# A change to a kernel

A Trainium2 kernel in Tile. Each change is traced through the code before it is run; then its result is given, and at the end why.

## The inputs

From the reference program:

~~~python
D_MODEL = 2048
BATCH = 1
SEQ = 512
DEPTH = 2
HEAD_DIM = 128
N_HEADS_NA = 6
N_HEADS_DIL = 6
N_HEADS_MEM = 4
W_NA = N_HEADS_NA * HEAD_DIM
W_DIL = N_HEADS_DIL * HEAD_DIM
W_MEM = N_HEADS_MEM * HEAD_DIM
MIX_WIDTH = W_NA + W_DIL + W_MEM
IN_SPLITS = (W_NA,) * 4 + (W_DIL,) * 4 + (W_MEM,) * 2
IN_COLS = sum(IN_SPLITS)
N_MEM = 256
GRID_W = 64
NA_WIN_ROWS = 8
NA_WIN_COLS = 16
NA_QCOL_BLOCK = 16
NA_KCOL_BLOCK = 32
DIL_CONFIGS = ((128, 1), (512, 4), (2048, 16))
ROPE_THETA = 10000.0
EPS = 1e-6
NEG = -1e30
SCALE = HEAD_DIM ** -0.5
kernel_name = "hybrid_natten_dilated_memory_encoder"
_drawn_inputs = setup_inputs
def setup_inputs(seed: int = 0) -> dict:
    key = jax.random.key(seed)
    ks = jax.random.split(key, 10)
    f32 = jnp.float32
    x = jax.random.normal(ks[0], (BATCH, SEQ, D_MODEL), f32)
    mem = jax.random.normal(ks[1], (BATCH, N_MEM, D_MODEL), f32)
    norm_g = 1.0 + 0.02 * jax.random.normal(ks[2], (DEPTH, D_MODEL), f32)
    w_in = jax.random.normal(ks[3], (DEPTH, D_MODEL, IN_COLS), f32) * D_MODEL ** -0.5
    na_rpb = 0.02 * jax.random.normal(ks[4], (DEPTH, N_HEADS_NA, 2 * NA_WIN_ROWS - 1, 2 * NA_WIN_COLS - 1), f32)
    mem_norm_g = 1.0 + 0.02 * jax.random.normal(ks[5], (D_MODEL,), f32)
    w_mem_kv = jax.random.normal(ks[6], (DEPTH, D_MODEL, 2 * W_MEM), f32) * D_MODEL ** -0.5
    w_out = jax.random.normal(ks[7], (DEPTH, MIX_WIDTH, D_MODEL), f32) * MIX_WIDTH ** -0.5
    final_g = 1.0 + 0.02 * jax.random.normal(ks[8], (D_MODEL,), f32)
    return {"x": x, "mem": mem, "norm_g": norm_g, "w_in": w_in, "na_rpb": na_rpb,
            "mem_norm_g": mem_norm_g, "w_mem_kv": w_mem_kv, "w_out": w_out, "final_g": final_g}
def setup_inputs(seed=0):
    import zlib
    import numpy as np
    out = dict(_drawn_inputs(seed))
    spreads = {}
    factors = {'norm_g': 8.0, 'na_rpb': 8.0, 'mem_norm_g': 8.0, 'final_g': 2.864}
    for name, (base, spread) in spreads.items():
        noise = np.random.default_rng([zlib.crc32(name.encode()), seed]).standard_normal(out[name].shape)
        drawn = base * np.exp(spread * noise) if base else spread * noise
        out[name] = __import__('jax').numpy.asarray(drawn.astype(out[name].dtype))
    for name, factor in factors.items():
        out[name] = (out[name] * factor).astype(out[name].dtype)
    return out
~~~

## The kernel

This version passes the check below.

~~~python
import math
from contextlib import ExitStack
import concourse.bass as bass
import concourse.tile as tile
from concourse import mybir
from concourse.masks import make_identity
from concourse._compat import with_exitstack
F32 = mybir.dt.float32
F32R = mybir.dt.float32r
I32 = mybir.dt.int32
BF16 = mybir.dt.bfloat16
AF = mybir.ActivationFunctionType
ALU = mybir.AluOpType
AX = mybir.AxisListType
PSUM = bass.MemoryType.PSUM
DRAM = bass.MemoryType.DRAM
P = 128
T = 512
D = 2048
KO = D // P
NL = 2
H_NA, H_DL, H_M = 6, 6, 4
NMEM = 256
SCALE = P ** -0.5
EPS = 1e-6
NEG = -1e30
ROWS = 8
W_HALF = 1024
W_BUFS = 4
AHEAD = 3
U_BUFS = 66
QK_PAIRS = 3
PAIRS = 4
TWO = {(s, h): QK_PAIRS for s, n in (("naq", 6), ("dlq", 6)) for h in range(n)}
TWO |= {("g", j): QK_PAIRS if j == 0 else PAIRS for j in range(0, 14, 2)}
PLAIN = 2
LAST = 2
WARM = 13
NA_TIMES = (7.0, 1.2, 3.0)
DIL_TIMES = (11.0, 1.3, 4.0)
MEM_TIMES = (4.0, 0.7, 3.5)
FIRST_LOADS = (0, 3, 2, 2, 2, 2, 2, 2)
SEQ = (
    [("v", 0)]
    + [("mv", 0)]
    + [("mk", h) for h in range(H_M)]
    + [("mq", h) for h in range(H_M)]
    + [(s, h) for h in range(4) for s in ("naq", "nak")]
    + [("v", 1)]
    + [(s, h) for h in range(4, 6) for s in ("naq", "nak")]
    + [(s, h) for h in range(2) for s in ("dlq", "dlk")]
    + [("v", 2)]
    + [(s, h) for h in range(2, 6) for s in ("dlq", "dlk")]
    + [("g", j) for j in range(16)]
    + [("o", j) for j in range(16)]
)
WPOS = {}
for _key in SEQ:
    WPOS[_key] = sum(4 if s in ("v", "mv") else 1 for s, _ in SEQ[:len(WPOS)])
MIX = [("m", h) for h in range(H_M)] + [("na", h) for h in range(H_NA)] + [("dl", h) for h in range(H_DL)]
NA_KB = [(0, 2), (0, 3), (1, 4), (2, 4)]
NA_COL = [0, 8, 24, 32]
NA_WIN = [128, 64, 64, 0]
NA_MASK = [0, 1, 1, 2]
NA_W = 256
@with_exitstack
def hybrid_kernel(ctx: ExitStack, tc: tile.TileContext, xT, memT, gains, rpbw, wts, cs_tab, dil_tab, na_tab, outT):
    nc = tc.nc
    cpool = ctx.enter_context(tc.tile_pool(name="cpool", bufs=1))
    sb = ctx.enter_context(tc.tile_pool(name="sb", bufs=2))
    ps = ctx.enter_context(tc.tile_pool(name="ps", bufs=1, space=PSUM))
    dpool = ctx.enter_context(tc.tile_pool(name="dpool", bufs=1, space=DRAM))
    uid = [0]
    def nm(s):
        uid[0] += 1
        return f"{s}_{uid[0]}"
    def f32t(tag, bufs, n=T):
        return sb.tile([P, n], F32, tag=tag, bufs=bufs, name=nm(tag))
    def f32rt(tag, bufs, n=T):
        return sb.tile([P, n], F32R, tag=tag, bufs=bufs, name=nm(tag))
    def u32():
        return f32t("u", U_BUFS)
    def u32r():
        return f32rt("u", U_BUFS)
    def tmp(n=T):
        return sb.tile([P, T], F32, tag="tmp", bufs=4, name=nm("tmp"))[:, :n]
    def x_tile(n):
        tag = ("p", "p", "p", "p", "pth", "pth", "ptl", "ptl")[n % 8]
        return f32t(tag, 4 if tag == "p" else 2)
    def acc_bank():
        return ps.tile([P, T], F32, tag="acc", bufs=4, name=nm("acc"))
    def sc_bank():
        return ps.tile([P, T], F32, tag="sc", bufs=3, name=nm("sc"))
    def stat():
        return sb.tile([P, 1], F32, tag="stat", bufs=24, name=nm("stat"))
    ones = cpool.tile([P, P], F32, tag="ones", name="ones")
    nc.gpsimd.memset(ones, 1.0)
    warm = cpool.tile([P, 1], F32, tag="warm", name="warm")
    eps = cpool.tile([P, 1], F32, tag="eps", name="eps")
    nc.gpsimd.memset(eps, EPS)
    x0 = x_tile(0)
    nc.scalar.dma_start(out=x0, in_=xT[0])
    g_sb = cpool.tile([P, 4 * KO], F32, tag="g_sb", name="g_sb")
    nc.scalar.dma_start(out=g_sb, in_=gains)
    ident = cpool.tile([P, P], F32, tag="ident", name="ident")
    make_identity(nc, ident)
    nc.scalar.activation(warm, ones[:, 0:1], AF.Exp)
    dil_sb = cpool.tile([P, 7 * P], F32, tag="dil_sb", name="dil_sb")
    rstd = cpool.tile([P, T], F32, tag="rstd", name="rstd")
    rstd_tok = cpool.tile([P, 4], F32, tag="rstd_tok", name="rstd_tok")
    rstd_m = cpool.tile([P, NMEM], F32, tag="rstd_m", name="rstd_m")
    rstd_mtok = cpool.tile([P, 2], F32, tag="rstd_mtok", name="rstd_mtok")
    ssq = cpool.tile([P, T], F32, tag="ssq", name="ssq")
    bank = sc_bank()
    for _ in range(WARM):
        nc.tensor.matmul(bank[:, :P], lhsT=ones, rhs=ones, start=True, stop=True)
    xs = dpool.tile([KO, P, T], F32, tag="xs", name="xs")
    ys = dpool.tile([KO, P, T], F32, tag="ys", name="ys")
    stream = []
    for layer in range(NL):
        at = 0
        twos = dict(TWO)
        twos.update({("o", j): PAIRS for j in range(PLAIN, KO if layer + 1 < NL else KO - LAST, 2)})
        second = False
        for key in SEQ:
            tiles = 4 if key[0] in ("v", "mv") else 1
            if second:
                second = False
            elif key in twos:
                two = {"at": at, "ns": twos[key]}
                stream += [(layer, key, part) for part in (
                    (at, 1), ("a", two), (at + 1, 1), ("b", two), ("s2 s4", two), ("s1 s3", two))]
                second = True
            else:
                stream += [(layer, key, (at + i // 2, i % 2)) for i in range(2 * tiles)]
            at += tiles
    ready = []
    used = [0]
    def load_half(layer, at, half, pieces, between):
        raw, hi, lo = f32t("wr", W_BUFS, W_HALF), f32rt("wh", W_BUFS, W_HALF), f32rt("wl", W_BUFS, W_HALF)
        n = W_HALF // pieces
        for c in range(0, W_HALF, n):
            nc.sync.dma_start(out=raw[:, c:c + n], in_=wts[layer, at, :, half * W_HALF + c:half * W_HALF + c + n])
            if c == 0:
                between()
            split(raw[:, c:c + n], hi[:, c:c + n], lo[:, c:c + n])
        return hi, lo
    def next_half(layer, key):
        n = used[0]
        assert stream[n][:2] == (layer, key)
        while len(ready) < min(n + 1 + AHEAD, len(stream)):
            m = len(ready)
            if isinstance(stream[m][2][0], str):
                ready.append(combine(stream[m][0], *stream[m][2]))
                continue
            def load_xs():
                for _ in range(FIRST_LOADS[m] if m < len(FIRST_LOADS) else 0):
                    load_x()
            if m > 0:
                load_xs()
            ready.append(load_half(stream[m][0], *stream[m][2], 2 if m == 0 else 1,
                                   load_xs if m == 0 else lambda: None))
        used[0] += 1
        w, ready[n] = ready[n], None
        return w
    def combine(layer, part, two):
        hi, lo = f32rt("wh", W_BUFS, W_HALF), f32rt("wl", W_BUFS, W_HALF)
        c = two["ns"] * P
        if part == "a":
            for i, name in enumerate("ab"):
                two[name] = f32t("wr", W_BUFS, W_HALF)
                nc.sync.dma_start(out=two[name], in_=wts[layer, two["at"] + i, :, :W_HALF])
            return split(two["a"], hi, lo)
        a, b = two["a"], two["b"]
        if part == "b":
            split(b[:, c:], hi[:, c:], lo[:, c:])
            a1, a2, b1, b2 = a[:, :c], a[:, T:T + c], b[:, :c], b[:, T:T + c]
            for out, x, y in ((b2, b1, b2), (b1, b1, a1), (a1, a1, b2), (a2, a2, a1)):
                nc.vector.tensor_tensor(out, x, y, ALU.add)
            return hi, lo
        w = a if part == "s2 s4" else b
        split(*(x.rearrange("p (h c) -> p h c", h=2)[:, :, :c] for x in (w, hi, lo)))
        return hi, lo
    def split(x, hi, lo):
        nc.scalar.copy(hi, x)
        nc.vector.tensor_tensor(lo, x, hi.bitcast(F32), ALU.subtract)
        return hi, lo
    def split_scaled(x, g, hi, lo):
        nc.scalar.activation(hi, x, AF.Copy, scale=g)
        nc.vector.scalar_tensor_tensor(lo, x, g, hi.bitcast(F32), ALU.mult, ALU.subtract)
        return hi, lo
    clock = [0.0]
    steps = []
    def pump():
        while steps and steps[0][0] <= clock[0]:
            steps.pop(0)[1]()
    def flush():
        while steps:
            steps.pop(0)[1]()
    def mm3(out, a, b, start, stop, parts=((0, 0), (0, 1), (1, 0)), shared=False):
        for n, (i, j) in enumerate(parts):
            nc.tensor.matmul(out, lhsT=a[i], rhs=b[j], start=start and n == 0, stop=stop and n == 2,
                             skip_group_check=shared)
        clock[0] += 3 * out.shape[-1] / 2400.0
    def gemm_t(l, key, act, n=T, beside=None):
        acc = acc_bank()
        for half in range(2):
            hi, lo = next_half(l, key)
            for k8 in range(8):
                if beside is not None and k8 % 4 == 0:
                    beside()
                ko = half * 8 + k8
                sl = slice(k8 * P, (k8 + 1) * P)
                mm3(acc[:, :n], (hi[:, sl], lo[:, sl]), act[ko], ko == 0, ko == KO - 1)
                pump()
        return acc
    def gemm_two(l, key, act, mixed, ns, take, tile2=lambda: f32t("pth", 2)):
        first, second, part = acc_bank(), acc_bank(), sc_bank()
        n = T // 2
        left, right = slice(0, n), slice(n, T)
        def plain(acc, w, k8s, kos, start=False):
            for k8, ko in zip(k8s, kos):
                sl = slice(k8 * P, (k8 + 1) * P)
                mm3(acc, (w[0][:, sl], w[1][:, sl]), act[ko], start and k8 == 0, False)
                pump()
        def product(out, w, c0, b, start=False, stop=False, shared=False):
            for i in range(ns):
                sl = slice(c0 + i * P, c0 + (i + 1) * P)
                mm3(out, (w[0][:, sl], w[1][:, sl]), b(i), start and i == 0, stop and i == ns - 1, shared=shared)
                pump()
        def half_of(k, ts):
            return lambda i: (act[k + i][0][:, ts], act[k + i][1][:, ts])
        def mixed_of(c):
            return lambda i: (mixed[i][c // 2][0][:, c % 2 * n:(c % 2 + 1) * n],
                              mixed[i][c // 2][1][:, c % 2 * n:(c % 2 + 1) * n])
        others = [k for k in range(8) if k % 4 >= ns]
        plain(first, next_half(l, key), range(8), range(8, KO), True)
        w = next_half(l, key)
        e1, e2, u2 = tile2(), tile2(), tmp(n)
        product(part[:, left], w, 0, half_of(0, left), start=True, stop=True, shared=True)
        nc.scalar.copy(e1[:, left], part[:, left])
        product(first[:, left], w, T, half_of(4, left))
        plain(first, w, others, others)
        plain(second, next_half(l, key), range(8), range(8, KO), True)
        w = next_half(l, key)
        plain(second, w, others, others)
        product(second[:, left], w, T, mixed_of(2), stop=True)
        w = next_half(l, key)
        product(part[:, left], w, 0, mixed_of(1), stop=True, shared=True)
        nc.scalar.copy(u2, part[:, left])
        product(first[:, right], w, T, half_of(4, right), stop=True)
        w = next_half(l, key)
        product(part[:, right], w, T, mixed_of(0), stop=True, shared=True)
        nc.vector.tensor_tensor(e1[:, right], part[:, right], u2, ALU.add)
        product(part[:, left], w, 0, mixed_of(3), stop=True, shared=True)
        nc.scalar.copy(e2[:, left], part[:, left])
        nc.vector.tensor_tensor(e1, first, e1, ALU.add)
        take(0, e1)
        nc.vector.tensor_tensor(e2[:, right], part[:, right], e2[:, left], ALU.add)
        nc.vector.tensor_tensor(e2, second, e2, ALU.subtract)
        take(1, e2)
    def seldom(work):
        turns = iter(range(100))
        return lambda: work() if next(turns) % 2 else None
    def whole(x):
        y = tmp()
        nc.vector.tensor_tensor(y, x[0].bitcast(F32), x[1].bitcast(F32), ALU.add)
        return y
    def mix_pair(y, z, tile2=lambda: f32t("p", 4)):
        n = T // 2
        c, d = tile2(), tile2()
        nc.vector.tensor_tensor(c[:, :n], y[:, :n], y[:, n:], ALU.subtract)
        nc.vector.scalar_tensor_tensor(c[:, n:], c[:, :n], -1.0, z[:, n:], ALU.mult, ALU.subtract)
        nc.vector.tensor_tensor(d[:, n:], z[:, n:], y[:, n:], ALU.subtract)
        nc.vector.tensor_tensor(d[:, :n], z[:, :n], c[:, n:], ALU.add)
        return split(c, u32r(), u32r()), split(d, u32r(), u32r())
    def gemm_v(l, key, act, ntok, hook=None, ko_first=False):
        accs = [acc_bank() for _ in range(ntok)]
        for q in range(8):
            hi, lo = next_half(l, key)
            if hook is not None:
                hook(q)
            if hook is not None and q == 0 and ko_first:
                for kk in range(2):
                    ts = [slice(t * P, (t + 1) * P) for t in range(ntok)]
                    sl = slice(kk * 512, (kk + 1) * 512)
                    for i, j in ((0, 0), (0, 1), (1, 0)):
                        w = (hi, lo)[j][:, sl]
                        for t in range(ntok):
                            nc.tensor.matmul(accs[t], lhsT=act[kk][i][:, ts[t]], rhs=w,
                                             start=kk + i + j == 0, stop=False)
                clock[0] += 6 * ntok * 512 / 2400.0
                continue
            for t in range(ntok):
                ts = slice(t * P, (t + 1) * P)
                for kk in range(2):
                    ko = 2 * q + kk
                    sl = slice(kk * 512, (kk + 1) * 512)
                    mm3(accs[t], (act[ko][0][:, ts], act[ko][1][:, ts]), (hi[:, sl], lo[:, sl]),
                        ko == 0, ko == KO - 1)
                    pump()
        return accs
    def add_square(src, first, n=T, acc=None):
        acc = ssq if acc is None else acc
        if first:
            nc.scalar.activation(acc[:, :n], src, AF.Square)
        else:
            sq = tmp(n)
            nc.scalar.activation(sq, src, AF.Square)
            eng = nc.vector if acc is ssq else nc.gpsimd
            eng.tensor_tensor(acc[:, :n], acc[:, :n], sq, ALU.add)
    def rsqrt(out, src_ps, n):
        a = sb.tile([P, 4], F32, tag="rs", bufs=4, name=nm("rs"))[:, :n]
        nc.vector.tensor_scalar(a, src_ps, 1.0 / D, EPS, ALU.mult, ALU.add)
        u = sb.tile([P, 4], F32, tag="rs", bufs=4, name=nm("rs"))[:, :n]
        nc.vector.tensor_scalar(out.bitcast(I32), a.bitcast(I32), -0.5, 1597463007.0, ALU.mult, ALU.add)
        for _ in range(3):
            nc.vector.tensor_tensor(u, out, out, ALU.mult)
            nc.vector.scalar_tensor_tensor(u, u, -0.5, a, ALU.mult, ALU.mult)
            nc.vector.scalar_tensor_tensor(out, u, 1.5, out, ALU.add, ALU.mult)
    def rms_sums(tok, n, *accs):
        nt = n // P
        pt = sc_bank()
        for t in range(nt):
            for i, acc in enumerate(accs):
                nc.tensor.matmul(pt[:, t:t + 1], lhsT=acc[:, t * P:(t + 1) * P], rhs=ones[:, 0:1],
                                 start=i == 0, stop=i == len(accs) - 1)
        rsqrt(tok, pt[:, :nt], nt)
        dg = tmp()
        for t in range(nt):
            c = slice(t * P, (t + 1) * P)
            nc.vector.tensor_scalar(dg[:, c], ident, tok[:, t:t + 1], None, ALU.mult)
        return dg
    def rms_rows(bc, dg, n):
        pb = sc_bank()
        for t in range(n // P):
            c = slice(t * P, (t + 1) * P)
            nc.tensor.matmul(pb[:, c], lhsT=ones, rhs=dg[:, c], start=True, stop=True)
        if bc is not None:
            nc.scalar.copy(bc, pb[:, :n])
        return pb
    def attend(name, q, score, v, order, first, gap, wait):
        out, probs, pts, bank = [], {}, {}, []
        def scores(qt):
            probs[qt] = score(qt)
        def transposes(n):
            tr = sc_bank()
            qs = order[n][1]
            w = len(qs) * P
            for i, (qt, col) in enumerate(qs):
                nc.tensor.transpose(tr[:, i * P:(i + 1) * P], probs[qt][:, col:col + P], ident)
            clock[0] += len(qs) * 0.107
            pts[n] = split(tr[:, :w], f32rt("pth", 2)[:, :w], f32rt("ptl", 2)[:, :w])
        def values(n):
            kt, qs = order[n]
            if n == 0:
                out.append(u32())
                bank.append(ps.tile([P, T], F32, tag="pv", bufs=1, name=nm("pv")))
            c0 = qs[0][0] * P
            mm3(bank[0][:, c0:c0 + len(qs) * P], v[kt], pts.pop(n), n == 0, n == len(order) - 1,
                ((0, 0), (1, 0), (0, 1)))
            if n == len(order) - 1:
                nc.scalar.copy(out[0], bank[0])
                nc.scalar.dma_start(out=ys[MIX.index(name)], in_=out[0])
        at = clock[0] + first
        for qt in range(4):
            steps.append((at, lambda qt=qt: scores(qt)))
            at += gap
        at += wait
        for n in range(len(order) + 1):
            if n < len(order):
                steps.append((at, lambda n=n: transposes(n)))
            if n > 0:
                steps.append((at, lambda n=n - 1: values(n)))
            at += 2 * gap
        steps.sort(key=lambda s: s[0])
    def softmax(s, neg_max, scale, src):
        l = stat()
        nc.scalar.activation(s, src, AF.Exp, bias=neg_max, scale=scale, accum_out=l)
        r = stat()
        nc.vector.reciprocal(r, l)
        nc.vector.tensor_scalar(s, s, r, None, ALU.mult)
    def biased_scores(q, k, qt, k0, w, bias, s):
        sc = sc_bank()
        qs = slice(qt * P, (qt + 1) * P)
        mm3(sc[:, :w], (q[0][:, qs], q[1][:, qs]), (k[0][:, k0:k0 + w], k[1][:, k0:k0 + w]), True, True)
        neg_max = stat()
        nc.vector.tensor_tensor_reduce(out=s, in0=sc[:, :w], in1=bias, scale=-1.0, scalar=3e38,
                                       op0=ALU.add, op1=ALU.min, accum_out=neg_max)
        softmax(s, neg_max, -1.0, s)
    def na_head(l, h, q, k, v, namask):
        e = sb.tile([P, 384], F32, tag="e", bufs=2, name=nm("e"))
        nc.sync.dma_start(out=e, in_=rpbw[l, h])
        nab = sb.tile([P, 3 * NA_W], F32, tag="nab", bufs=1, name=nm("nab"))
        def score(cb):
            m = slice(NA_MASK[cb] * NA_W, (NA_MASK[cb] + 1) * NA_W)
            if cb != 2:
                nc.gpsimd.tensor_tensor(nab[:, m], e[:, NA_WIN[cb]:NA_WIN[cb] + NA_W], namask[NA_MASK[cb]],
                                        ALU.add)
            s = f32t("p", 4)
            k0 = NA_COL[cb] * ROWS
            at = k0 - NA_KB[cb][0] * P
            if at:
                nc.gpsimd.memset(s[:, :at], 0.0)
                nc.gpsimd.memset(s[:, at + NA_W:at + NA_W + at], 0.0)
            biased_scores(q, k, cb, k0, NA_W, nab[:, m], s[:, at:at + NA_W])
            return s
        order = []
        for kt in (0, 3, 1, 2):
            order.append((kt, [(cb, (kt - NA_KB[cb][0]) * P) for cb in range(4) if NA_KB[cb][0] <= kt < NA_KB[cb][1]]))
        attend(("na", h), q, score, v, order, *NA_TIMES)
    def dil_head(h, q, k, v):
        def score(qt):
            s = f32t("p", 4)
            biased_scores(q, k, qt, 0, T, dil_sb[:, (3 - qt) * P:(7 - qt) * P], s)
            return s
        attend(("dl", h), q, score, v, [(kt, [(qt, kt * P) for qt in range(4)]) for kt in range(4)], *DIL_TIMES)
    def mem_head(h, q, mk, v):
        def score(qt):
            sc = sc_bank()
            qs = slice(qt * P, (qt + 1) * P)
            mm3(sc[:, :NMEM], (q[0][:, qs], q[1][:, qs]), mk, True, True)
            neg_max = stat()
            nc.vector.tensor_reduce(neg_max, sc[:, :NMEM], AX.X, ALU.max, negate=True)
            s = f32t("p", 4)
            softmax(s[:, :NMEM], neg_max, 1.0, sc[:, :NMEM])
            return s
        attend(("m", h), q, score, v, [(kt, [(qt, kt * P) for qt in range(4)]) for kt in range(2)], *MEM_TIMES)
    def act_tile(l, ko, x):
        return split_scaled(x, g_sb[:, l * KO + ko:l * KO + ko + 1], u32r(), u32r())
    xraw = [x0]
    diag = []
    squared = [0]
    def load_x():
        x = x_tile(len(xraw))
        nc.sync.dma_start(out=x, in_=xT[len(xraw)])
        xraw.append(x)
    act = []
    def next_act(l):
        ko = len(act)
        x = x_tile(ko)
        nc.sync.dma_start(out=x, in_=xs[ko])
        act.append(act_tile(l, ko, x))
    for l in range(NL):
        mem = []
        macc = sb.tile([P, NMEM], F32, tag="e", bufs=2, name=nm("macc")) if l == 0 else None
        def memory_tile():
            raw = u32()
            k2 = len(mem) // 2
            nc.sync.dma_start(out=raw.rearrange("p (k n) -> p k n", k=2),
                              in_=memT[2 * k2:2 * k2 + 2].rearrange("k p n -> p k n"))
            hi, lo = u32r(), u32r()
            for i in range(2):
                ko, c = 2 * k2 + i, slice(i * NMEM, (i + 1) * NMEM)
                mem.append(split_scaled(raw[:, c], g_sb[:, 2 * KO + ko:2 * KO + ko + 1], hi[:, c], lo[:, c]))
                if l == 0:
                    add_square(raw[:, c], ko == 0, NMEM, macc)
        def beside_first(q):
            if l > 0:
                while len(act) < min(2 * q + 6, KO):
                    next_act(l)
            else:
                tiles = range(len(act), min(2 * q + 4, KO))
                for ko in tiles:
                    act.append(act_tile(0, ko, xraw[ko]))
                while squared[0] < (0, 2, 5, 8, 11, 14, 16, 16)[q]:
                    add_square(xraw[squared[0]], squared[0] == 0)
                    squared[0] += 1
            if q >= 4:
                memory_tile()
            at = 6 if l == 0 else 3
            if q == at:
                diag.append(rms_sums(rstd_tok, T, ssq))
            if q == at + 1:
                rms_rows(rstd, diag.pop(), T)
        def beside_mv(q):
            if q < 4:
                memory_tile()
        def scaled(x, scale, out):
            nc.vector.scalar_tensor_tensor(out, x, scale, rstd, ALU.mult, ALU.mult)
            return split(out, u32r(), u32r())
        def turned(x, scale):
            u = tmp()
            nc.vector.scalar_tensor_tensor(u[64:], x[:64], scale, rope_s[:64], ALU.mult, ALU.mult)
            nc.vector.scalar_tensor_tensor(u[:64], x[64:], scale, rope_s[64:], ALU.mult, ALU.mult)
            nc.vector.scalar_tensor_tensor(x, x, scale, rope_c, ALU.mult, ALU.mult)
            nc.vector.tensor_tensor(x, x, u, ALU.add)
            return split(x, u32r(), u32r())
        def qk_tiles(key, rotate):
            out = []
            def take(i, x):
                scale = (SCALE, 1.0)[i]
                out.append(turned(x, scale) if rotate else scaled(x, scale, x))
            gemm_two(l, key, act, mixed, QK_PAIRS, take, u32)
            return out
        mixed = []
        def mix_acts():
            i = len(mixed)
            if i < QK_PAIRS:
                mixed.append(mix_pair(whole(act[i]), whole(act[4 + i]), u32))
        def v_split(accs, scales):
            out = []
            for t, acc in enumerate(accs):
                out.append(split_scaled(acc, scales[:, t:t + 1], u32r(), u32r()))
            return out
        def head_v(v, i):
            return [(hi[:, i * P:(i + 1) * P], lo[:, i * P:(i + 1) * P]) for hi, lo in v]
        def memory_heads():
            accs = gemm_v(l, ("mv", 0), mem, 2, beside_mv)
            mk = []
            for h in range(H_M):
                if h % 2 == 0:
                    hi, lo = u32r(), u32r()
                t = tmp(NMEM)
                c = slice((h % 2) * NMEM, (h % 2 + 1) * NMEM)
                if h == 0 and l == 0:
                    diag.append(rms_sums(rstd_mtok, NMEM, macc))
                acc = gemm_t(l, ("mk", h), mem, NMEM)
                if h == 0:
                    if l == 0:
                        rms_rows(rstd_m, diag.pop(), NMEM)
                    mv = v_split(accs, rstd_mtok)
                nc.vector.tensor_tensor(t, acc[:, :NMEM], rstd_m, ALU.mult)
                mk.append(split(t, hi[:, c], lo[:, c]))
            for h in range(H_M):
                q = scaled(gemm_t(l, ("mq", h), act, beside=seldom(mix_acts)), SCALE, tmp())
                mem_head(h, q, mk[h], head_v(mv, h))
        for n in range(H_NA + H_DL):
            if n % 4 == 0:
                v = v_split(gemm_v(l, ("v", n // 4), act, 4, beside_first if n == 0 else None,
                                   n == 0 and l == 0), rstd_tok)
            if n == 0:
                memory_heads()
                masks = [u32(), u32()]
                nc.sync.dma_start(out=masks[0], in_=na_tab[:, :T])
                nc.sync.dma_start(out=masks[1][:, :NA_W], in_=na_tab[:, T:])
                namask = [masks[0][:, :NA_W], masks[0][:, NA_W:], masks[1][:, :NA_W]]
            if n == H_NA - 1:
                if l == 0:
                    nc.sync.dma_start(out=dil_sb, in_=dil_tab)
                rope_c, rope_s = u32(), u32()
                for table, rows in ((rope_c, cs_tab[0]), (rope_s, cs_tab[1])):
                    nc.sync.dma_start(out=table, in_=rows)
                    nc.gpsimd.tensor_tensor(table, table, rstd, ALU.mult)
            if n < H_NA:
                na_head(l, n, *qk_tiles(("naq", n), False), head_v(v, n % 4), namask)
            else:
                dil_head(n - H_NA, *qk_tiles(("dlq", n - H_NA), True), head_v(v, n % 4))
        gated = []
        def head():
            y = u32()
            nc.sync.dma_start(out=y, in_=ys[len(gated)])
            gated.append(y)
            return y
        def gate(z, y):
            e = tmp()
            nc.vector.tensor_tensor(e, z, rstd, ALU.mult)
            nc.scalar.activation(e, e, AF.Silu)
            nc.vector.tensor_tensor(y, y, e, ALU.mult)
        for j in range(KO):
            if ("g", j) in TWO:
                y = [head(), head()]
                gemm_two(l, ("g", j), act, mixed, TWO["g", j], lambda i, z: gate(z, y[i]), u32)
                if j == 0:
                    for i in range(QK_PAIRS, PAIRS):
                        mixed.append(mix_pair(whole(act[i]), whole(act[4 + i])))
            elif ("g", j - 1) not in TWO:
                y = head()
                gate(gemm_t(l, ("g", j), act), y)
        assert not steps
        mix = [split(y, u32r(), u32r()) for y in gated]
        act = []
        out = []
        mixed = []
        def load_old(j):
            old = f32t("p", 4)
            nc.sync.dma_start(out=old, in_=xT[j] if l == 0 else xs[j])
            return old
        def new_x(j, x):
            add_square(x, j == 0)
            if l + 1 < NL:
                nc.sync.dma_start(out=xs[j], in_=x)
            else:
                nc.scalar.activation(x, x, AF.Copy, scale=g_sb[:, 3 * KO + j:3 * KO + j + 1])
                out.append(x)
        for j in range(PLAIN):
            old = load_old(j)
            acc = gemm_t(l, ("o", j), mix)
            x = u32()
            nc.vector.tensor_tensor(x, acc, old, ALU.add)
            new_x(j, x)
            for i in range(j * PAIRS // PLAIN, (j + 1) * PAIRS // PLAIN):
                mixed.append(mix_pair(gated[i], gated[PAIRS + i]))
        end = KO if l + 1 < NL else KO - LAST
        for j in range(PLAIN, end, 2):
            olds = [load_old(j), load_old(j + 1)]
            def take(i, e):
                x = u32()
                nc.vector.tensor_tensor(x, e, olds[i], ALU.add)
                new_x(j + i, x)
            gemm_two(l, ("o", j), mix, mixed, PAIRS, take)
            if l + 1 < NL and j == end - 4:
                for _ in range(4):
                    next_act(l + 1)
        mixed = None
    cols = range(KO - LAST, KO)
    olds, ws = {}, {}
    for j in cols:
        olds[j] = u32()
        nc.sync.dma_start(out=olds[j], in_=xs[j])
        out.append(u32())
    n = T // 2
    spans = [slice(0, n), slice(n, T)]
    squares = [[ssq[:, ts]] for ts in spans]
    def project(half, j, between=None):
        ts = spans[half]
        acc = acc_bank()
        if j not in ws:
            ws[j] = [next_half(NL - 1, ("o", j)) for _ in range(2)]
        for ko in range(KO):
            w, sl = ws[j][ko // 8], slice(ko % 8 * P, (ko % 8 + 1) * P)
            mm3(acc[:, :n], (w[0][:, sl], w[1][:, sl]), (mix[ko][0][:, ts], mix[ko][1][:, ts]), ko == 0, ko == KO - 1)
            if between is not None and ko == 5:
                between()
        x = out[j][:, ts]
        nc.vector.tensor_tensor(x, acc[:, :n], olds[j][:, ts], ALU.add)
        sq = tmp(n)
        nc.scalar.activation(sq, x, AF.Square)
        squares[half].append(sq)
        nc.scalar.activation(x, x, AF.Copy, scale=g_sb[:, 3 * KO + j:3 * KO + j + 1])
    nc.scalar.activation(warm, out[KO - LAST - 1][:, 0:1], AF.Abs_reciprocal_sqrt)
    def scales(half):
        pb = sc_bank()[:, :n]
        for i, sq in enumerate(squares[half]):
            nc.tensor.matmul(pb, lhsT=ones, rhs=sq, start=i == 0, stop=i == LAST)
        r, a, u = tmp(n), f32t("p", 4)[:, :n], f32t("p", 4)[:, :n]
        nc.scalar.activation(r, pb, AF.Abs_reciprocal_sqrt, bias=eps, scale=1.0 / D)
        nc.vector.tensor_scalar(a, pb, 1.0 / D, EPS, ALU.mult, ALU.add)
        nc.vector.tensor_tensor(u, r, r, ALU.mult)
        nc.vector.scalar_tensor_tensor(u, u, -0.5, a, ALU.mult, ALU.mult)
        nc.vector.scalar_tensor_tensor(r, u, 1.5, r, ALU.add, ALU.mult)
        return r
    def finish(half, bc):
        ts = spans[half]
        j0 = 0
        for k in (1, 3, 4, 4, 4):
            y = f32t("wr", W_BUFS, W_HALF).rearrange("p (j n) -> p j n", j=4)
            for j in range(k):
                nc.vector.tensor_tensor(y[:, j], out[j0 + j][:, ts], bc, ALU.mult)
            nc.sync.dma_start(out=outT[j0:j0 + k, :, ts].rearrange("j p n -> p j n"), in_=y[:, :k])
            j0 += k
    for j in cols:
        project(0, j)
    for j in cols:
        project(1, j, (lambda: finish(0, scales(0))) if j == cols[0] else None)
    finish(1, scales(1))
GRID_W, CB = 64, 16
def _tables(np):
    tok = np.arange(T).reshape(ROWS, GRID_W).T.reshape(T)
    half = P // 2
    inv = np.power(np.float32(10000.0), -np.arange(half, dtype=np.float32) / np.float32(half)).astype(np.float32)
    ang = tok.astype(np.float32)[None, :] * inv[:, None]
    cos, sin = np.cos(ang).astype(np.float32), np.sin(ang).astype(np.float32)
    cs = np.stack([np.concatenate([cos, cos]), np.concatenate([sin, -sin])])
    c, r = np.divmod(np.arange(P), ROWS)
    dlt = ((r[None, None] - r[:, None, None]) * GRID_W + (np.arange(7)[None, :, None] - 3) * CB
           + c[None, None] - c[:, None, None])
    n = (np.abs(dlt) <= 64).astype(int) + ((dlt % 4 == 0) & (np.abs(dlt) <= 256)) + (dlt % 16 == 0)
    dil = np.array([NEG, 0.0, math.log(2.0), math.log(3.0)], np.float32)[n].reshape(P, 7 * P)
    na = []
    for cb in (0, 1, 3):
        start = np.clip(cb * CB + c - CB // 2, 0, GRID_W - CB)
        kc = NA_COL[cb] + np.arange(NA_W) // ROWS
        ok = (kc[None] >= start[:, None]) & (kc[None] < start[:, None] + CB)
        na.append(np.where(ok, 0.0, NEG).astype(np.float32))
    return tok, cs, dil, np.concatenate(na, axis=1)
def _layout(np, i):
    tok, cs, dil, na = _tables(np)
    w_in, w_kv, w_out = (np.asarray(i[k], np.float32) for k in ("w_in", "w_mem_kv", "w_out"))
    start = {}
    at = 0
    for name, width in zip(("naq", "nak", "nav", "nag", "dlq", "dlk", "dlv", "dlg", "mq", "mg"),
                           (768,) * 8 + (512,) * 2):
        start[name] = at
        at += width
    wts = np.empty((NL, 80, P, D), np.float32)
    for l in range(NL):
        at = 0
        vcols = np.concatenate([w_in[l][:, start["nav"]:start["nav"] + 768],
                                w_in[l][:, start["dlv"]:start["dlv"] + 768]], axis=1)
        rows = np.concatenate([np.arange(P) + {"m": 12, "na": 0, "dl": 6}[s] * P + h * P for s, h in MIX])
        for s, j in SEQ:
            if s in ("v", "mv"):
                a = w_kv[l][:, 512:] if s == "mv" else vcols[:, j * 512:(j + 1) * 512]
                wts[l, at:at + 4] = a.reshape(4, 4, P, 512).transpose(0, 2, 1, 3).reshape(4, P, D)
                at += 4
                continue
            if s == "mk":
                a = w_kv[l][:, j * P:(j + 1) * P]
            elif s == "o":
                a = w_out[l][rows, j * P:(j + 1) * P]
            elif s == "g":
                head, h = MIX[j]
                c0 = start[head + "g"] + h * P if head != "m" else start["mg"] + h * P
                a = w_in[l][:, c0:c0 + P]
            else:
                a = w_in[l][:, start[s] + j * P:start[s] + (j + 1) * P]
            wts[l, at] = a.reshape(KO, P, P).transpose(1, 0, 2).reshape(P, D)
            at += 1
    gains = np.concatenate([np.asarray(g, np.float32).reshape(KO, P).T for g in
                            (i["norm_g"][0], i["norm_g"][1], i["mem_norm_g"], i["final_g"])], axis=1)
    pad = np.pad(np.asarray(i["na_rpb"], np.float32), ((0, 0), (0, 0), (0, 0), (16, 16)))
    rpbw = np.stack([pad[:, :, 7 - r:15 - r, 15 - c:63 - c].swapaxes(2, 3) for c in range(CB) for r in range(ROWS)],
                    axis=2).reshape(NL, H_NA, P, 48 * ROWS)
    return {
        "xT": np.ascontiguousarray(np.asarray(i["x"], np.float32)[0][tok].T).reshape(KO, P, T),
        "memT": np.ascontiguousarray(np.asarray(i["mem"], np.float32)[0].T).reshape(KO, P, NMEM),
        "gains": np.ascontiguousarray(gains),
        "rpbw": np.ascontiguousarray(rpbw),
        "wts": wts,
        "cs": np.ascontiguousarray(cs),
        "dil": np.ascontiguousarray(dil),
        "na": np.ascontiguousarray(na),
    }, tok
def kernel(**inputs):
    import numpy as np
    import concourse.bacc as bacc
    from concourse.bass_utils import run_bass_kernel_spmd
    arrays, tok = _layout(np, inputs)
    nc = bacc.Bacc("TRN2", target_bir_lowering=False, num_devices=1, dynamic_dma_scratch_size=1024)
    feeds, args = {}, []
    for name, a in arrays.items():
        feeds[f"in_{name}"] = a
        args.append(nc.dram_tensor(f"in_{name}", a.shape, F32, kind="ExternalInput").ap())
    args.append(nc.dram_tensor("outT", (KO, P, T), F32, kind="ExternalOutput").ap())
    with tile.TileContext(nc) as tc:
        hybrid_kernel(tc, *args)
    r = run_bass_kernel_spmd(nc, [feeds], core_ids=[0])
    got = np.asarray(r.results[0]["outT"]).reshape(D, T)
    out = np.empty((1, T, D), np.float32)
    out[0, tok] = got.T
    return out
~~~

## The check

Each version is built for the chip and then run in the instruction-level simulator with its race detector on. The run must end, and the outputs must be finite and agree with the reference within bounds. A version can fail by a data race, a semaphore race, a deadlock, NaN or inf, wrong values, a read of memory that it has not written, or a refusal by the build. The simulator fills memory that was never written with NaN and refuses most reads of bytes that still belong to an earlier tile. Tile gives a tile its slot at its first write; tiles of one tag take their slots in the order in which the code first writes them, while other ready work may be reordered; a deadlock over slots is found when the kernel is built. The race detector takes semaphore waits and drains, with what follows from them, as order. Queue order serves between TensorE's matmuls and transposes, except in the row-tile case below; on another engine it does not order a compute instruction's write after an earlier compute instruction's read, whatever the distance. It also counts as data races, when nothing orders them, two engines on one PSUM bank and 32-partition quadrant, reads included; two matmuls from different row tiles of one tiling mode into one bank and quadrant; and two Pool instructions in which different Q7 cores both read or both write the same 16 partitions, the cores being counted from each operand's start partition. A wait on an engine's compute instruction covers its earlier compute instructions. Most reads of SBUF or PSUM bytes last written under another tensor's name are refused, padding included.

## Change 1, to the kernel above

~~~diff
--- before.py
+++ after.py
@@ -32,6 +32,7 @@
 QK_PAIRS = 3
 PAIRS = 4
 TWO = {(s, h): QK_PAIRS for s, n in (("naq", 6), ("dlq", 6)) for h in range(n)}
+TWO["mq", 2] = QK_PAIRS
 TWO |= {("g", j): QK_PAIRS if j == 0 else PAIRS for j in range(0, 14, 2)}
 PLAIN = 2
 LAST = 2
@@ -98,10 +99,10 @@
     warm = cpool.tile([P, 1], F32, tag="warm", name="warm")
     eps = cpool.tile([P, 1], F32, tag="eps", name="eps")
     nc.gpsimd.memset(eps, EPS)
+    g_sb = cpool.tile([P, 4 * KO], F32, tag="g_sb", name="g_sb")
+    nc.scalar.dma_start(out=g_sb, in_=gains)
     x0 = x_tile(0)
     nc.scalar.dma_start(out=x0, in_=xT[0])
-    g_sb = cpool.tile([P, 4 * KO], F32, tag="g_sb", name="g_sb")
-    nc.scalar.dma_start(out=g_sb, in_=gains)
     ident = cpool.tile([P, P], F32, tag="ident", name="ident")
     make_identity(nc, ident)
     nc.scalar.activation(warm, ones[:, 0:1], AF.Exp)
@@ -522,9 +523,12 @@
                     mv = v_split(accs, rstd_mtok)
                 nc.vector.tensor_tensor(t, acc[:, :NMEM], rstd_m, ALU.mult)
                 mk.append(split(t, hi[:, c], lo[:, c]))
-            for h in range(H_M):
+            for h in range(2):
                 q = scaled(gemm_t(l, ("mq", h), act, beside=seldom(mix_acts)), SCALE, tmp())
                 mem_head(h, q, mk[h], head_v(mv, h))
+            def take(i, x):
+                mem_head(2 + i, scaled(x, SCALE, x), mk[2 + i], head_v(mv, 2 + i))
+            gemm_two(l, ("mq", 2), act, mixed, QK_PAIRS, take, u32)
         for n in range(H_NA + H_DL):
             if n % 4 == 0:
                 v = v_split(gemm_v(l, ("v", n // 4), act, 4, beside_first if n == 0 else None,
@@ -643,7 +647,7 @@
     def finish(half, bc):
         ts = spans[half]
         j0 = 0
-        for k in (1, 3, 4, 4, 4):
+        for k in ((1, 3, 4, 4, 4), (2, 4, 4, 3, 2, 1))[half]:
             y = f32t("wr", W_BUFS, W_HALF).rearrange("p (j n) -> p j n", j=4)
             for j in range(k):
                 nc.vector.tensor_tensor(y[:, j], out[j0 + j][:, ts], bc, ALU.mult)
~~~

### Trace

1. Hunks in order.
 - `TWO["mq", 2] = QK_PAIRS`: the weight stream treats mq2 and mq3 as one pair; tags `wr`, `wh`, `wl`.
 - `g_sb` and its DMA move ahead of `x0` on the scalar queue; no tag changes.
 - `for h in range(2)`, then `take` and `gemm_two(l, ("mq", 2), ...)`: tags `u`, `acc`, `sc`, `tmp`, and through `mem_head` also `p`, `stat`, `pth`, `ptl`, `pv`.
 - `finish`: half 1 takes chunks (2, 4, 4, 3, 2, 1); tag `wr` and `outT`.

2. Does the stream agree with its consumer? At ("mq", 2) the builder emits (at,1), a, (at+1,1), b, "s2 s4", "s1 s3", sets `second`, and skips ("mq", 3) while `at` advances by one each time. `gemm_two` calls `next_half` six times: plain first, w, plain second, w, w, w. All six carry key ("mq", 2), so `assert stream[n][:2] == (layer, key)` holds. Columns at and at+1 are heads 2 and 3.

3. Are three `mixed` entries ready with only two plain mq heads? `gemm_t` calls `beside` at k8 = 0 and 4 in each half, four turns; `seldom` works on turns 1 and 3, so two per head. Head 0 makes entries 0 and 1, head 1 makes entry 2, and its last call is stopped by `if i < QK_PAIRS`. `mixed_of` reads i = 0..2: written beforehand.

4. Does tag `u` (66) hold? After mk: act 32, v 8, mv 4, mk 4, total 48. Mixed adds 12, giving 60. At the takes there are e1, e2 and two (hi, lo) pairs, at most six more: 66 even as a bound, and the mk pair of heads 0 and 1 is dead after head 1's scores. No overflow here. `scaled(x, SCALE, x)` is an in-place SBUF operation on VectorE against `rstd`, already written by `beside_first`.

5. When do the steps of heads 2 and 3 run? `take(0, e1)` and `take(1, e2)` have only two `nc.vector.tensor_tensor` lines between them: no `mm3`, so `clock[0]` does not move, and no pump. Both `attend` calls compute the same `at = clock[0] + first`. With c that clock, both give scores at c+4.0, 4.7, 5.4, 6.1, then transposes 0 at c+10.3. `steps.sort(key=lambda s: s[0])` is stable, so the code writes s0(2), s0(3), s1(2), s1(3), s2(2), s2(3), s3(2), s3(3), then tr0(2), tr0(3), and so on. Formerly a whole `gemm_t`, 16 x 0.64 = 10.24, lay between head 2 and head 3; scores of one head ended before the next began.

6. Can eight score tiles fit? `s = f32t("p", 4)` has four slots. Each probability tile is read by both `transposes(0)` and `transposes(1)` at columns 0 and 128, so it is live until its head's last transposes. s0(2), s0(3), s1(2), s1(3) take all four. The first write of s2(2) is the Exp activation in `softmax`; it needs one of them released.

7. Could reordering free one early, for example by transposing s0(2) ahead of s2(2)? The transposes write `tr = sc_bank()`, tag `sc`, three banks. Their first writes come in code order after the `sc` banks of s2(2), s2(3), s3(2) and s3(3). The first three of those can at most fill all three banks; s2(2)'s bank is read by `src` in its Exp, which waits for a `p` slot, and those of s2(3) and s3(2) wait behind it. The s3(3) bank therefore gets no slot, and tr0(2) behind it gets none either. The cycle is: Exp of s2(2) needs a `p` slot; that needs tr0(2) and tr1(2); these need `sc` banks; these need Exp of s2(2). `tr0` additionally reads probs[2] itself. No ready work breaks it.

8. Is `pv` a second trouble? `bufs=1`, and values 0 of head 3 comes in code before values 1 of head 2. Values 1 of head 2 might be hoisted, so this alone is less certain; step 7 is met earlier.

9. `g_sb` swap: `gains` and xT[0] go to different tiles, and each reader follows its own load. Closed.

10. `finish`: 2+4+4+3+2+1 = 16, each k at most 4, so `y[:, :k]` fits `j=4` and j0 runs 0, 2, 6, 10, 13, 15 through column 15. Each `wr` tile is released by its output DMA. Closed.

11. Weighing: stream, mixed and `u` counts hold. The two heads queued at one clock value need eight live `p` tiles in four slots, with the transposes that would free them behind full `sc` banks. This holds in layer 0 on every schedule, so the slot deadlock should be found while the kernel is built, before any value is computed.

Verdict before the run: it deadlocks (chance of passing: 4 in 100).

### Result

The version deadlocked.

~~~text
DeadlockException: Deadlock detected!
Tile nab_500_2250 (needed by I-2314, InstTensorTensor from kernel.py::399) is waiting for a slot of tag 'nab' of pool 'sb' (bufs=1); all of that tag's slots are held by nab_438_1969.
Tile sc_395_1749 (needed by I-1750, InstMatmult from kernel.py::203) is waiting for a slot of tag 'sc' of pool 'ps' (bufs=3); all of that tag's slots are held by sc_380_1713, sc_385_1725, sc_390_1737.
Tile p_382_1719 (needed by I-1721, InstActivation from kernel.py::380) is waiting for a slot of tag 'p' of pool 'sb' (bufs=4); all of that tag's slots are held by p_362_1671, p_367_1683, p_372_1695, p_377_1707.
Tile e_622_2818 (needed by I-2819, InstDMACopy from kernel.py::394) is waiting for a slot of tag 'e' of pool 'sb' (bufs=2); all of that tag's slots are held by e_499_2248, e_561_2534.
Tile wr_479_2150 (needed by I-2151, InstDMACopy from kernel.py::173) is waiting for a slot of tag 'wr' of pool 'sb' (bufs=4); all of that tag's slots are held by wr_428_1903, wr_429_1905, wr_430_1928, wr_471_2120.
Tile wh_431_1929 (needed by I-1932, InstTensorCopy from kernel.py::186) is waiting for a slot of tag 'wh' of pool 'sb' (bufs=4); all of that tag's slots are held by wh_342_1563, wh_400_1764, wh_421_1852, wh_426_1901.
If the tiles on a line above must be live at the same time, raise bufs= for their tag or give some of them another tag.
  line 740, in kernel: with tile.TileContext(nc) as tc:
~~~

## Trying a fix

Steps 5 to 7 found it. `p_382_1719`, needed by the Exp I-1721, is the fifth score tile; four `p` tiles hold all slots. `sc_380_1713`, `sc_385_1725`, `sc_390_1737` fill `sc`, so `sc_395_1749` and every transpose behind it wait. Head 3's steps need a later start.

~~~diff
--- before.py
+++ after.py
@@ -417,5 +417,5 @@
             return s
         attend(("dl", h), q, score, v, [(kt, [(qt, kt * P) for qt in range(4)]) for kt in range(4)], *DIL_TIMES)
-    def mem_head(h, q, mk, v):
+    def mem_head(h, q, mk, v, later=0.0):
         def score(qt):
             sc = sc_bank()
@@ -427,5 +427,6 @@
             softmax(s[:, :NMEM], neg_max, 1.0, sc[:, :NMEM])
             return s
-        attend(("m", h), q, score, v, [(kt, [(qt, kt * P) for qt in range(4)]) for kt in range(2)], *MEM_TIMES)
+        attend(("m", h), q, score, v, [(kt, [(qt, kt * P) for qt in range(4)]) for kt in range(2)],
+               MEM_TIMES[0] + later, *MEM_TIMES[1:])
     def act_tile(l, ko, x):
         return split_scaled(x, g_sb[:, l * KO + ko:l * KO + ko + 1], u32r(), u32r())
@@ -528,5 +529,5 @@
                 mem_head(h, q, mk[h], head_v(mv, h))
             def take(i, x):
-                mem_head(2 + i, scaled(x, SCALE, x), mk[2 + i], head_v(mv, 2 + i))
+                mem_head(2 + i, scaled(x, SCALE, x), mk[2 + i], head_v(mv, 2 + i), i * 10.24)
             gemm_two(l, ("mq", 2), act, mixed, QK_PAIRS, take, u32)
         for n in range(H_NA + H_DL):
~~~

Head 2 ends with values at c+13.1; head 3 scores from c+14.24 and ends at c+23.34. The naq0 pair takes at least 19.52, so NA scores start no earlier than c+26.52 and no heads interleave. The risk is tag `u`: act 32, v 8, mv 4, mk 2, mixed 12, two queries 4, masks 2 make 64, and `e1` gives 65 of 66; head 2's query then frees two before its output. A hidden fault in the paired mq product is the remaining doubt. Chance of passing: 88 in 100.

The patched version passed the check.

The run confirms that a later start for head 3 lets the version build and pass with all hunks of the change in place; the patched version was not run on a chip. It does not prove the `u` count, the exact spacing of 10.24 or any one hunk alone. The patch cures the fault for the check and keeps the pair. It gives up head 3's earlier start; that head's steps fall beside the naq0 product with either start, and the patch only moves them later in it. Another place is the `p` tag's `bufs`, if SBUF has room; that was not tried, and it would leave the order over `pv` that step 8 doubts.

## Why change 1 failed

The deciding rule is that a tile takes its slot at its first write and that tiles of one tag do so in the order of the code, which is a stated property of Tile; bufs 4 and 3 come from the code. Before the change, a `gemm_t` of 16 x 0.64 = 10.24 lay between two memory heads. One head's transposes, at c+10.3 and c+11.7, were therefore queued before the next head's scores, which came no earlier than c+14.24, since the pumped steps' own matmuls move the clock further.

On a chip. The build stops while the instructions are being ordered, so no program exists and nothing reaches a chip.

The trace in hindsight. The forecast before the first run was right. Step 5 supplied the interleaved order; steps 6 and 7 decided it by closing the cycle between `p` and `sc`, and they hold. Step 8's doubt about `pv` is not settled, since the build stopped before it; the patched version does not queue two memory heads at one clock value, so it lacks that order. The `g_sb` reorder and the `finish` chunks remain in the patched version, which agrees with steps 9 and 10. It also keeps the `TWO` entry and the paired `gemm_two`, which agrees with steps 2 to 4.

To carry over. When work queued by a simulated clock is moved into a callback called twice with little or no clock advance between, write out the merged step order and count the live tiles of each tag against its bufs, up to the first step that frees one.
